# A change to a kernel

A Trainium2 kernel in Tile. Each change is traced through the code before it is run; then its result is given, and at the end why.

## The inputs

From the reference program:

~~~python
D_MODEL = 2048
BATCH = 1
SEQ = 512
DEPTH = 1
DEC_BATCH = 8
DEC_SEQ = 1
PAST_LEN = 2048
PAGE_SIZE = 128
HEAD_DIM = 128
BRANCH_WIDTH = D_MODEL // 4
POOL_WIDTH = BRANCH_WIDTH
POOL_WINDOWS = (2, 4, 8, 16)
POOL_GDIM = POOL_WIDTH // len(POOL_WINDOWS)
POOL_BUF = max(POOL_WINDOWS) - 1
DIL_PAIRS = ((128, 1), (512, 4), (2048, 16))
N_DIL = len(DIL_PAIRS)
DIL_HEADS = BRANCH_WIDTH // HEAD_DIM
DIL_WIDTH = DIL_HEADS * HEAD_DIM
MEM_LEN = 256
MEM_HEADS = 4
MEM_WIDTH = MEM_HEADS * HEAD_DIM
MIX_WIDTH = POOL_WIDTH + DIL_WIDTH + MEM_WIDTH
IN_COLS = 2 * POOL_WIDTH + 3 * N_DIL * DIL_WIDTH + DIL_WIDTH + 2 * MEM_WIDTH
BAND_BLOCK = 128
EPS = 1e-6
ATTN_SCALE = HEAD_DIM ** -0.5
kernel_name = 'hybrid_pool_dilated_memory_step'
_first_inputs = setup_inputs
_narrow_inputs = setup_inputs
~~~

The reference program's inputs, by name, type and shape:

~~~text
x_prompt: float32 [1, 512, 2048]
x_sample: float32 [8, 1, 2048]
state_pool: float32 [1, 8, 15, 512]
cache_dil_w128: float32 [1, 8, 128, 2, 4, 128]
cache_dil_w512: float32 [1, 8, 512, 2, 4, 128]
cache_dil_w2048: float32 [1, 8, 2048, 2, 4, 128]
cache_mem_kv: float32 [1, 8, 256, 2, 4, 128]
mem_prompt: float32 [1, 256, 2048]
norm_g: float32 [1, 2048]
w_in: float32 [1, 2048, 7168]
pool_w: float32 [1, 4, 128, 128]
pool_scale: float32 [1, 512]
dil_q_norm: float32 [1, 3, 128]
dil_k_norm: float32 [1, 3, 128]
mem_norm_g: float32 [1, 2048]
w_mem_kv: float32 [1, 2048, 1024]
mem_q_norm: float32 [1, 128]
mem_k_norm: float32 [1, 128]
w_out: float32 [1, 1536, 2048]
~~~

## The kernel

This version passes the check below.

~~~python
from contextlib import ExitStack
import numpy as np
import concourse.bacc as bacc
import concourse.bass as bass
import concourse.tile as tile
from concourse import bass_isa, mybir
from concourse.bass_utils import run_bass_kernel_spmd
from concourse.masks import make_identity
F32 = mybir.dt.float32
F32R = mybir.dt.float32r
AF = mybir.ActivationFunctionType
ALU = mybir.AluOpType
AX = mybir.AxisListType
RADD = bass_isa.ReduceOp.add
RMAX = bass_isa.ReduceOp.max
P = 128
D = 2048
KB = D // P
SEQ = 512
NS = 8
NT = SEQ + NS
HT = NT // 2
ML = 256
NH = 4
NG = 3
WINS = ((128, 1), (512, 4), (2048, 16))
POOLW = (2, 4, 8, 16)
EPS = 1e-6
SCALE = 128 ** -0.5
NEG = -1e30
CB_U, CB_GP, CB_QKV, CB_GD, CB_QM, CB_GM = 0, 4, 8, 44, 48, 52
NZ = 56
NM = 8
NO = 16
KO = 12
GC_X, GC_M, GC_DQ, GC_DK, GC_MQ, GC_MK, GC_PS = 0, 16, 32, 35, 38, 39, 40
NGC = 44
YORDER = (8, 9, 10, 11, 4, 5, 6, 7, 3, 2, 1, 0)
D2D = ((16, 1, 8128), (16, 7, 4672), (16, 23, 5696))
class Clock:
    LAT = 0.12
    def __init__(self):
        self.pe = 0.0
        self.free = {"act": 0.0, "dve": 0.0, "pool": 0.0, "sp": 0.0, "hbm": 0.0}
        self.last = 0.0
        self.written = {}
        self.used = {}
        self.held = []
    def after(self, ins, outs):
        t = 0.0
        for a in ins:
            t = max(t, self.written.get(a.tensor.name, 0.0))
        for a in outs:
            t = max(t, self.used.get(a.tensor.name, 0.0))
        return t
    def done(self, t, ins, outs):
        for a in ins:
            n = a.tensor.name
            self.used[n] = max(self.used.get(n, 0.0), t)
        for a in outs:
            n = a.tensor.name
            self.used[n] = max(self.used.get(n, 0.0), t)
            self.written[n] = t
        self.last = max(self.last, t)
    def use(self, eng, dur, ins, outs, shared=True):
        if eng == "pe":
            dep = max([self.written.get(a.tensor.name, 0.0) for a in ins])
            self.pe = max(self.pe, dep) + dur
            end = self.pe
            for a in ins:
                n = a.tensor.name
                self.used[n] = max(self.used.get(n, 0.0), end)
            for a in outs:
                n = a.tensor.name
                self.written[n] = max(self.written.get(n, 0.0), end + self.LAT)
                self.used[n] = max(self.used.get(n, 0.0), end)
            self.last = max(self.last, end + self.LAT)
            return
        start = max(self.free[eng], self.after(ins, outs))
        if eng == "dve" and shared and not any(a.tensor.name.startswith("ps") for a in ins):
            for s, e in self.held:
                if s <= start < e:
                    start = e
        end = start + dur
        self.free[eng] = end
        self.done(end + self.LAT, ins, outs)
    def hold(self, s, e):
        if s < self.free["dve"]:
            self.free["dve"] += e - s
        self.held = [h for h in self.held if h[1] > self.pe] + [(s, e)]
    def dma(self, nbytes, ins, outs):
        s = max(self.free["sp"], self.after(ins, outs)) + 0.57
        self.free["sp"] = s
        end = max(self.free["hbm"], s + 0.8) + nbytes / 345e3
        self.free["hbm"] = end
        self.done(end + 3.0, ins, outs)
    def backlog(self, eng):
        return self.free[eng] - self.pe
def nfree(ap):
    n = 1
    for s in ap.shape[1:]:
        n *= s
    return n
def trunk(ctx, tc, nc, I, O):
    ck = Clock()
    sb = ctx.enter_context(tc.tile_pool(name="sb", bufs=1))
    ps_m = ctx.enter_context(tc.tile_pool(name="ps_m", bufs=2, space=bass.MemoryType.PSUM))
    ps_b = ctx.enter_context(tc.tile_pool(name="ps_b", bufs=4, space=bass.MemoryType.PSUM))
    cnt = [0]
    rings = {}
    def ring(tag, bufs, name):
        old = rings.setdefault(tag, [])
        old.append(name)
        if len(old) > bufs:
            ck.used[name] = ck.used.get(old[-1 - bufs], 0.0)
    def st(shape, tag, bufs=1, dt=F32):
        cnt[0] += 1
        t = sb.tile(shape, dt, tag=tag, bufs=bufs, name=f"{tag}_{cnt[0]}")
        ring(tag, bufs, t.tensor.name)
        return t
    def row(tag, bufs):
        return st([P, NT], tag, bufs)
    def psum_m():
        cnt[0] += 1
        t = ps_m.tile([P, 2, 512], F32, tag="m", name=f"psm_{cnt[0]}")
        ring("psm", 2, t.tensor.name)
        return t
    def psum_b():
        cnt[0] += 1
        t = ps_b.tile([P, 512], F32, tag="b", name=f"psb_{cnt[0]}")
        ring("psb", 4, t.tensor.name)
        return t
    def act(out, in_, func, scale=1.0, bias=0.0, accum=None):
        kw = {} if accum is None else {"accum_out": accum}
        nc.scalar.activation(out=out, in_=in_, func=func, scale=scale, bias=bias, **kw)
        aps = [v for v in (scale, bias) if not isinstance(v, float)]
        extra = 0.093 * (len(aps) + len(kw))
        ck.use("act", nfree(out) * 0.000833 + 0.1 + extra, [in_] + aps, [out] + list(kw.values()))
    def tables():
        nc.scalar.preload_act_table_set("natural_log_exp_and_others")
        ck.free["act"] += 2.6
    def d_tt(out, in0, in1, op):
        nc.vector.tensor_tensor(out=out, in0=in0, in1=in1, op=op)
        ck.use("dve", nfree(out) * 0.00104 + 0.08, [in0, in1], [out])
    def d_stt(out, in0, scalar, in1, op0, op1):
        nc.vector.scalar_tensor_tensor(out=out, in0=in0, scalar=scalar, in1=in1, op0=op0, op1=op1)
        aps = [] if isinstance(scalar, float) else [scalar]
        ck.use("dve", nfree(out) * 0.00104 + 0.08, [in0, in1] + aps, [out])
    def d_ts(out, in0, s1, op0, s2=None, op1=None):
        kw = {"scalar2": None} if s2 is None else {"scalar2": s2, "op1": op1}
        nc.vector.tensor_scalar(out=out, in0=in0, scalar1=s1, op0=op0, **kw)
        aps = [] if isinstance(s1, float) else [s1]
        ck.use("dve", nfree(out) * 0.00075 + 0.08, [in0] + aps, [out])
    def d_copy(out, in_):
        nc.vector.tensor_copy(out, in_)
        ck.use("dve", nfree(out) * 0.001 + 0.08, [in_], [out])
    def d_red(out, in_, op, axis):
        nc.vector.tensor_reduce(out=out, in_=in_, op=op, axis=axis)
        ck.use("dve", nfree(in_) * 0.00104 + 0.08, [in_], [out], False)
    def d_ttr(out, in0, in1, op0, op1, init, accum):
        nc.vector.tensor_tensor_reduce(out=out, in0=in0, in1=in1, scale=1.0, scalar=init, op0=op0, op1=op1,
                                       accum_out=accum)
        aps = [] if isinstance(init, float) else [init]
        ck.use("dve", nfree(out) * 0.00104 + 0.1, [in0, in1] + aps, [out, accum])
    def d_recip(out, in_):
        nc.vector.reciprocal(out=out, in_=in_)
        ck.use("dve", nfree(out) * 0.0083 + 0.08, [in_], [out], False)
    def p_ar(t, op=RADD):
        nc.gpsimd.partition_all_reduce(t, t, P, op)
        ck.use("pool", nfree(t) * 0.00563 + 0.35, [t], [t])
        e = ck.free["pool"]
        ck.hold(e - nfree(t) * 0.00563 - 0.1, e - 1.15)
    def p_tt(out, in0, in1, op):
        nc.gpsimd.tensor_tensor(out=out, in0=in0, in1=in1, op=op)
        ck.use("pool", nfree(out) * 0.0021 + 0.1, [in0, in1], [out])
    def mm(out, lhsT, rhs, start, stop):
        nc.tensor.matmul(out, lhsT=lhsT, rhs=rhs, start=start, stop=stop)
        n = nfree(rhs)
        d = 2 * max(0.107, n / 1200.0) if lhsT.dtype == F32 else max(0.107, n * 0.000456 + 0.0015)
        ck.use("pe", d, [lhsT, rhs], [out])
    def tr(out, in_):
        nc.tensor.transpose(out, in_, ident)
        ck.use("pe", 0.109, [in_], [out])
    def load(out, in_, queue=None):
        (queue or nc.sync).dma_start(out=out, in_=in_)
        ck.dma(4 * P * nfree(out), [], [out])
    def store(out, in_):
        nc.sync.dma_start(out=out, in_=in_)
        ck.dma(4 * P * nfree(in_), [in_], [])
    tasks = []
    def advance(task):
        ck.last = ck.pe
        try:
            next(task[1])
        except StopIteration:
            return False
        task[0] = ck.last + 1.0
        return True
    def busy():
        return ck.backlog("dve") > 2.5 or ck.backlog("act") > 2.5
    def tick():
        budget = ck.pe + 1.2
        for task in list(tasks):
            if task[0] > ck.pe:
                continue
            if ck.pe > budget or busy():
                break
            if not advance(task):
                tasks.remove(task)
    def flush():
        n = 0
        while tasks:
            push()
            n += 1
            assert n < 2000
    free = {"tmp": 3, "sq": 2, "vt": 3, "psb": 4}
    def take(tag, n=1):
        while free[tag] < n:
            yield
        free[tag] -= n
    def give(tag, n=1):
        free[tag] += n
    def push():
        for task in list(tasks):
            if not advance(task):
                tasks.remove(task)
    def need(tag, n=1):
        for _ in range(400):
            if free[tag] >= n:
                break
            push()
        free[tag] -= n
    def spawn(gen):
        tasks.append([ck.pe, gen])
    def chain(*gens):
        for g in gens:
            yield from g
    flags = {}
    def wait_for(*keys):
        while not all(flags.get(k) for k in keys):
            yield
    ident = st([P, P], "ident")
    gains = st([P, NGC], "gains")
    gains_r = st([P, GC_PS - GC_DQ], "gains_r")
    eps_t = st([P, 1], "eps")
    warm = st([P, 1], "warm")
    masks = st([P, 512], "masks")
    pfix = st([P, 4, 4, 4], "pfix")
    zero = st([P, P], "zero")
    rs_x = row("rsx", 1)
    acc_m = st([P, 2, ML], "mx", 1)
    rs_m = acc_m[:, 0, :]
    kmem = [st([P, ML], f"kmem{h}") for h in range(NH)]
    vmem = [st([P, ML], f"vmem{h}") for h in range(NH)]
    poolw = {}
    spool = {}
    qs = st([P, NH, NG, NS], "qs")
    qms = st([P, NH, NS], "qms")
    cs = st([P, NG, NS, 2, NH], "cs")
    tail = st([P, 4, 24], "tail")
    ysm = st([P, NH, NS], "ysm")
    xh = [st([P, NT], f"xh{k}", dt=F32R) for k in range(KB)]
    xl = [st([P, NT], f"xl{k}", dt=F32R) for k in range(KB)]
    Y = {}
    QKB = 8
    VNB = 8
    def bc(ap, n):
        return ap.to_broadcast(list(ap.shape[:-1]) + [n])
    def mid(ap, n):
        return ap.unsqueeze(1).to_broadcast([ap.shape[0], n] + list(ap.shape[1:]))
    def cls(ap):
        return ap.rearrange("p (r t) -> p r t", r=4)
    def halves(ap):
        return ap.rearrange("p (s c) -> p s c", s=2)
    jobs = []
    def job(src, nkb, lhs, sections, done, wide=True):
        jobs.append((src, nkb, lhs, sections, done, wide))
        return len(jobs) - 1
    raws = []
    groups = []
    raw_t = {}
    split_t = {}
    nxt_raw = [0]
    nxt_q = [0]
    RAWB = 10
    SPREAD = 8
    SPB = 6
    FIRST = 4
    WARM = 9
    d2d_q = []
    d2d = {"rate": 0.0, "acc": 0.0}
    def build_stream():
        for k in range(KB):
            raws.append((("first", k), I["w_first"][:, FIRST * k:FIRST * k + FIRST, :]))
        for seq in groups[1:]:
            for j, k in seq:
                raws.append(((j, k), jobs[j][0][:, k:k + 4, :]))
    def emit_raw(queue=None):
        i = nxt_raw[0]
        if i >= len(raws):
            return
        nxt_raw[0] += 1
        raw_t[i] = st([P, 4, P], "wraw", RAWB)
        load(raw_t[i], raws[i][1], queue)
        d2d["acc"] += d2d["rate"]
        while d2d["acc"] >= 1.0 and d2d_q:
            o, s = d2d_q.pop(0)
            nc.sync.dma_start(out=o, in_=s)
            ck.dma(4 * o.shape[0] * nfree(o), [], [])
            d2d["acc"] -= 1.0
    def emit_split():
        i = nxt_q[0]
        if i >= len(raws):
            return
        nxt_q[0] += 1
        r = raw_t.pop(i)
        hi = st([P, 4, P], "whi", SPB, F32R)
        lo = st([P, 4, P], "wlo", SPB, F32R)
        act(hi, r, AF.Copy)
        d_tt(lo, r, hi.bitcast(F32), ALU.subtract)
        split_t[raws[i][0]] = (hi, lo)
        emit_raw()
    pend = []
    def flush_pend():
        while pend:
            pend.pop(0)[1]()
    accs = {}
    def run_jobs(seq, each=None, before=None):
        fin = [] if before else pend
        for j, q in seq:
            _, nkb, lhs, sections, done, wide = jobs[j]
            if q == 0 and wide:
                t = psum_m()
                accs[j] = [t[:, s, 0:c1 - c0] for s, (c0, c1) in enumerate(sections)]
            elif q == 0:
                need("psb", len(sections))
                accs[j] = [psum_b()[:, 0:c1 - c0] for c0, c1 in sections]
                if len(sections) == 2:
                    accs[j].append(None)
            acc = accs[j]
            whi, wlo = split_t.pop((j, q))
            for k in range(q, q + 4):
                if before:
                    before(k)
                mh, ml = lhs(k)
                for n, (w, m) in enumerate(((whi, mh), (whi, ml), (wlo, mh))):
                    for s, (c0, c1) in enumerate(sections):
                        mm(acc[s], w[:, k % 4, :], m[:, c0:c1], k == 0 and n == 0, k == nkb - 1 and n == 2)
                if each:
                    each(k)
                if k % 4 == 3:
                    emit_split()
                if flags.get("x"):
                    for p in [p for p in pend if p[0] or flags.get("mem")]:
                        pend.remove(p)
                        p[1]()
                tick()
            if q + 4 == nkb:
                fin.append((len(sections) == 2, lambda done=done, acc=acc: done(acc)))
        if before:
            pend.extend(fin)
    def run_first(prepare):
        accs = []
        for j in range(FIRST):
            if jobs[j][5]:
                t = psum_m()
                accs.append([t[:, s, 0:HT] for s in range(2)] + [t])
            else:
                need("psb", 2)
                accs.append([psum_b()[:, 0:HT] for _ in SEC] + [None])
        for k in range(KB):
            whi, wlo = split_t.pop(("first", k))
            mh, ml = xs(k)
            for n, (w, m) in enumerate(((whi, mh), (whi, ml), (wlo, mh))):
                for s, (c0, c1) in enumerate(SEC) if k == 0 else ():
                    for j in range(FIRST):
                        mm(accs[j][s], w[:, j, :], m[:, c0:c1], n == 0, False)
            for j in range(FIRST) if k else ():
                for n, (w, m) in enumerate(((whi, mh), (whi, ml), (wlo, mh))):
                    for s, (c0, c1) in enumerate(SEC):
                        mm(accs[j][s], w[:, j, :], m[:, c0:c1], False, k == KB - 1 and n == 2)
                if k == KB - 1:
                    jobs[j][4](accs[j])
            prepare(k)
    def run_last(j):
        t = psum_m()
        xr = xres.pop(j - first_o)
        o = row("tmp", 3)
        for s, (c0, c1) in enumerate(SEC):
            acc = t[:, s, 0:c1 - c0]
            for k in range(KO):
                whi, wlo = split_t[j, k - k % 4]
                mh, ml = xs(k)
                for n, (w, m) in enumerate(((whi, mh), (whi, ml), (wlo, mh))):
                    mm(acc, w[:, k % 4, :], m[:, c0:c1], k == 0 and n == 0, k == KO - 1 and n == 2)
                if k == 0:
                    flush_pend()
            d_tt(o[:, c0:c1], acc, xr[:, c0:c1], ALU.add)
            store(O["o_y"][j - first_o][:, c0:c1], o[:, c0:c1])
    def rsqrt_steps(v, n):
        w = v.shape[-1]
        yield from take("tmp", 2)
        y0 = row("tmp", 3)[:, 0:w]
        t = row("tmp", 3)[:, 0:w]
        act(t, v, AF.Ln, scale=1.0 / n, bias=eps_t)
        act(y0, t, AF.Exp, scale=-0.5)
        act(t, y0, AF.Square)
        yield
        d_stt(t, v, n * EPS, t, ALU.add, ALU.mult)
        d_stt(v, t, -3.0 * n, y0, ALU.add, ALU.mult)
        give("tmp", 2)
    def norm_task(z, w, gcol, after):
        yield from take("sq")
        sq = row("sq", 2)[:, 0:w]
        act(sq, z, AF.Square)
        yield
        p_ar(sq)
        yield
        yield from rsqrt_steps(sq, P)
        d_stt(z, z, gains_r[:, gcol - GC_DQ:gcol - GC_DQ + 1], sq, ALU.mult, ALU.mult)
        give("sq")
        yield
        after()
    memt = {}
    def mem_evac(i):
        h = i % NH
        def key(acc):
            z = kmem[h]
            d_tt(z, acc[0], rs_m, ALU.mult)
            give("psb")
            def after():
                store(O["o_mem"][0, h], z)
                flags["kmem", h] = True
            spawn(norm_task(z, ML, GC_MK, after))
        def value(acc):
            need("vt")
            z = row("vt", 3)[:, 0:ML]
            d_tt(z, acc[0], rs_m, ALU.mult)
            give("psb")
            store(O["o_mem"][1, h], z)
            def g():
                yield
                yield from take("psb")
                b = psum_b()
                for kk in range(2):
                    tr(b[:, kk * P:(kk + 1) * P], z[:, kk * P:(kk + 1) * P])
                give("vt")
                yield
                act(vmem[h], b[:, 0:ML], AF.Copy)
                give("psb")
                flags["vmem", h] = True
            spawn(g())
        return key if i < NH else value
    SEC = ((0, HT), (HT, NT))
    def evac(z, acc):
        for s, (c0, c1) in enumerate(SEC):
            d_tt(z[:, c0:c1], acc[s], rs_x[:, c0:c1], ALU.mult)
        if len(acc) > 2:
            give("psb", 2)
    qt = {}
    kt = {}
    vn = {}
    def q_first(h):
        def f(acc):
            z = row("qk", QKB)
            if acc[2] is not None:
                act(z.rearrange("p (s c) -> p s c", s=2), acc[2][:, :, 0:HT], AF.Copy)
            else:
                for s, (c0, c1) in enumerate(SEC):
                    d_copy(z[:, c0:c1], acc[s])
                give("psb", 2)
            qt[NG, h] = z
            def after():
                d_copy(qms[:, h, :], z[:, SEQ:NT])
                flags["q", NG, h] = True
            def g():
                yield from wait_for("x")
                d_tt(z, z, rs_x, ALU.mult)
                yield
                yield from norm_task(z, NT, GC_MQ, after)
            spawn(g())
        return f
    def q_evac(g, h):
        def f(acc):
            z = row("qk", QKB)
            evac(z, acc)
            qt[g, h] = z
            def after():
                d_copy(qs[:, h, g, :], z[:, SEQ:NT])
                flags["q", g, h] = True
            spawn(norm_task(z, NT, GC_DQ + g, after))
        return f
    def k_evac(g, h):
        def f(acc):
            z = row("qk", QKB)
            evac(z, acc)
            kt[g, h] = z
            def after():
                d_copy(cs[:, g, :, 0, h], z[:, SEQ:NT])
                store(O["o_kv"][g, 0, h], z[:, 0:SEQ])
                flags["k", g, h] = True
            spawn(norm_task(z, NT, GC_DK + g, after))
        return f
    kp = {}
    def blocks(z, tag, bufs):
        t = row(tag, bufs)
        for b in range(4):
            act(cls(t[:, b * P:(b + 1) * P]), cls(z[:, 0:SEQ])[:, :, 32 * b:32 * b + 32], AF.Copy)
        return t
    def v_evac(g, h):
        def f(acc):
            need("vt")
            z = row("vt", 3)
            evac(z, acc)
            def gen():
                d_copy(cs[:, g, :, 1, h], z[:, SEQ:NT])
                yield
                store(O["o_kv"][g, 1, h], z[:, 0:SEQ])
                zb = z
                if g == 0:
                    yield from take("tmp")
                    zb = blocks(z, "tmp", 3)
                    yield
                yield from take("psb")
                b = psum_b()
                for r in range(4):
                    tr(b[:, r * P:(r + 1) * P], zb[:, r * P:(r + 1) * P])
                if g == 0:
                    give("tmp")
                give("vt")
                yield
                v = row("vn", VNB)
                act(v[:, 0:SEQ], b, AF.Copy)
                give("psb")
                vn[g, h] = v
                flags["v", g, h] = True
            spawn(gen())
        return f
    def gate_evac(i, n):
        def f(acc):
            Y[i] = row(f"y{i}", 1)
            evac(Y[i], acc)
            if n:
                def gen():
                    yield
                    for k in range(i - n + 1, i + 1):
                        act(Y[k], Y[k], AF.Silu)
                        flags["gate", k] = True
                    tables()
                spawn(gen())
        return f
    def inverse_steps(z):
        yield from take("tmp")
        t = row("tmp", 3)[:, 0:SEQ]
        act(t, z, AF.Ln)
        act(t, t, AF.Exp, scale=-1.0)
        yield
        d_tt(z, z, t, ALU.mult)
        d_stt(z, z, -2.0, t, ALU.add, ALU.mult)
        give("tmp")
    def finish_y(y, o, u):
        d_tt(y, y, o, ALU.mult)
        give("psb")
        yield from inverse_steps(u)
        d_stt(y, y, -1.0, u, ALU.mult, ALU.mult)
        yield
    def mem_attn(h):
        yield from wait_for(("q", NG, h), ("kmem", h), ("vmem", h), ("gate", 8 + h))
        q = qt[NG, h]
        yield from take("psb", 2)
        a = [psum_b(), psum_b()]
        s = st([P, 1920], "S")[:, 0:1024].rearrange("p (k c) -> p k c", k=2)
        for kk in range(2):
            mm(a[kk], kmem[h][:, kk * P:(kk + 1) * P], q[:, 0:SEQ], True, True)
            yield
        m = row("mx", 1)[:, 0:SEQ]
        act(s[:, 0, :], a[0], AF.Copy)
        d_tt(m, a[1], s[:, 0, :], ALU.max)
        yield
        p_ar(m, RMAX)
        yield
        d_tt(s[:, 0, :], s[:, 0, :], m, ALU.subtract)
        d_tt(s[:, 1, :], a[1], m, ALU.subtract)
        give("psb", 2)
        yield
        act(s, s, AF.Exp, scale=SCALE)
        yield
        u = row("mx", 1)[:, 0:SEQ]
        d_tt(u, s[:, 0, :], s[:, 1, :], ALU.add)
        yield from take("psb")
        o = psum_b()
        for kk in range(2):
            mm(o, vmem[h][:, kk * P:(kk + 1) * P], s[:, kk, :], kk == 0, kk == 1)
        yield
        p_ar(u)
        yield
        yield from finish_y(Y[8 + h][:, 0:SEQ], o, u)
        flags["mattn", h] = True
    def dil_attn(h):
        yield from wait_for(*[(c, g, h) for g in range(NG) for c in "qkv"], ("gate", 4 + h))
        kp[h] = blocks(kt[0, h], "kp", 1)
        s = st([P, 1920], "S")
        wins = [(256 * b, min(64, P - 32 * b), 32 * b) for b in range(4)]
        def win(t, b):
            n, t0 = wins[b][1:]
            return cls(t)[:, :, t0:t0 + n]
        def near(b):
            o, n, _ = wins[b]
            return s[:, o:o + 4 * n].rearrange("p (r t) -> p r t", r=4)
        far = s[:, 896:1920].rearrange("p (g c) -> p g c", g=2)
        mk1 = masks[:, 0:256].rearrange("p (r t) -> p r t", r=4)
        for g in (1, 2):
            yield from take("psb")
            a = psum_b()
            for r in range(4):
                blk = slice(r * P, (r + 1) * P)
                mm(a[:, blk], kt[g, h][:, blk], qt[g, h][:, blk], True, True)
            yield
            d_tt(far[:, g - 1, :].rearrange("p (r t) -> p r t", r=4), cls(a),
                 mid(masks[:, 256 + (g - 1) * P:256 + g * P], 4), ALU.add)
            give("psb")
        for b0 in (0, 2):
            yield from take("psb")
            a = psum_b()
            for b in (b0, b0 + 1):
                n = wins[b][1]
                o = a[:, (b - b0) * 256:(b - b0) * 256 + 4 * n]
                mm(o, kp[h][:, b * P:(b + 1) * P], win(qt[0, h][:, 0:SEQ], b), True, True)
            yield
            for b in (b0, b0 + 1):
                n = wins[b][1]
                o = a[:, (b - b0) * 256:(b - b0) * 256 + 4 * n]
                d_tt(near(b), o.rearrange("p (r t) -> p r t", r=4), mk1[:, :, 0:n], ALU.add)
            give("psb")
        m = row("mx", 1)[:, 0:SEQ]
        d_tt(m, far[:, 0, :], far[:, 1, :], ALU.max)
        for b in range(4):
            d_tt(win(m, b), win(m, b), near(b), ALU.max)
        yield
        p_ar(m, RMAX)
        yield
        d_tt(far, far, mid(m, 2), ALU.subtract)
        for b in range(4):
            d_tt(near(b), near(b), win(m, b), ALU.subtract)
        yield
        act(s, s, AF.Exp, scale=SCALE)
        yield
        u = row("mx", 1)[:, 0:SEQ]
        d_tt(u, far[:, 0, :], far[:, 1, :], ALU.add)
        for b in range(4):
            d_tt(win(u, b), win(u, b), near(b), ALU.add)
        yield from take("psb")
        o = psum_b()
        for g in (1, 2):
            for r in range(4):
                blk = slice(r * P, (r + 1) * P)
                mm(o[:, blk], vn[g, h][:, blk], far[:, g - 1, blk], g == 1 and r == 0, False)
        yield
        p_ar(u)
        for b in range(4):
            mm(win(o, b), vn[0, h][:, b * P:(b + 1) * P], near(b), False, b == 3)
        yield
        yield from finish_y(Y[4 + h][:, 0:SEQ], o, u)
        flags["attn", h] = True
    units = [(kind, h, bq) for kind in "md" for h in range(NH) for bq in range(4)]
    s_k = {}
    s_v = {}
    s_at = {"k": 0, "a": 0}
    def sample_load(kind, h, bq, c):
        n = 512 if kind == "m" else 768
        t = st([P, 768], "s" + c, 2)[:, 0:n]
        load(t, I[kind + c + "s"][h, bq])
        return t
    def sample_next():
        i = s_at["k"]
        if i < len(units):
            s_at["k"] = i + 1
            s_k[i] = sample_load(*units[i], "k")
            s_v[i] = sample_load(*units[i], "v")
    def sample_scores():
        for i, (kind, h, bq) in enumerate(units):
            while i not in s_k:
                yield
            kx = s_k[i]
            ck.last = max(ck.last, ck.written[kx.tensor.name])
            yield
            bs = slice(2 * bq, 2 * bq + 2)
            if kind == "m":
                yield from wait_for(("q", NG, h))
                kv = kx.rearrange("p (b j) -> p b j", b=2)
                d_tt(kv, kv, bc(qms[:, h, bs].unsqueeze(2), ML), ALU.mult)
            else:
                yield from wait_for(*[(c, g, h) for g in range(NG) for c in "qkv"], ("gate", 4 + h))
                if bq == 0:
                    yield from sample_self(h)
                kv = kx.rearrange("p (g b j) -> p g b j", g=NG, b=2)
                d_tt(kv, kv, bc(qs[:, h, :, bs].unsqueeze(3), P), ALU.mult)
            yield
            p_ar(kx)
            yield
            s_at["a"] = i + 1
    def sample_values():
        for i, (kind, h, bq) in enumerate(units):
            while s_at["a"] <= i:
                yield
            yield from (sample_mem if kind == "m" else sample_dil)(h, bq, s_k.pop(i), s_v.pop(i))
            keep = ck.last
            sample_next()
            ck.last = keep
            if kind == "m" and h == NH - 1 and bq == 3:
                for k in range(NH):
                    yield from wait_for(("gate", 8 + k))
                    d_tt(Y[8 + k][:, SEQ:NT], Y[8 + k][:, SEQ:NT], ysm[:, k, :], ALU.mult)
                    flags["smem", k] = True
            if kind == "d" and bq == 3:
                flags["sdil", h] = True
            yield
    def sample_mem(h, bq, kx, vx):
        bs = slice(2 * bq, 2 * bq + 2)
        kv = kx.rearrange("p (b j) -> p b j", b=2)
        vv = vx.rearrange("p (b j) -> p b j", b=2)
        mx = st([P, 2], "smx", 2)
        z = st([P, 2], "sz", 2)
        y = st([P, 2], "sy", 2)
        d_red(mx, kv, ALU.max, AX.X)
        d_ts(mx, mx, -SCALE, ALU.mult)
        yield
        for b in range(2):
            act(kv[:, b, :], kv[:, b, :], AF.Exp, scale=SCALE, bias=mx[:, b:b + 1], accum=z[:, b:b + 1])
        yield
        d_recip(z, z)
        for b in range(2):
            d_ttr(vv[:, b, :], vv[:, b, :], kv[:, b, :], ALU.mult, ALU.add, 0.0, y[:, b:b + 1])
        d_tt(ysm[:, h, bs], y, z, ALU.mult)
    selfs = {}
    def sample_self(h):
        ss = st([P, NG, NS], "ss", 2)
        nself = st([P, NS], "nself", 2)
        d_tt(ss, qs[:, h], cs[:, :, :, 0, h], ALU.mult)
        yield
        p_ar(ss.rearrange("p g b -> p (g b)"))
        yield
        d_red(nself, ss.rearrange("p g b -> p b g"), ALU.max, AX.X)
        d_ts(nself, nself, -SCALE, ALU.mult)
        yield
        selfs[h] = (ss, nself)
    def sample_dil(h, bq, kx, vx):
        ss, nself = selfs[h]
        bs = slice(2 * bq, 2 * bq + 2)
        kv = kx.rearrange("p (g b j) -> p g b j", g=NG, b=2)
        vv = vx.rearrange("p (g b j) -> p g b j", g=NG, b=2)
        mx = st([P, 2], "smx", 2)
        z = st([P, 2], "sz", 2)
        zs = st([P, 2], "szs", 2)
        y = st([P, 2], "sy", 2)
        y2 = st([P, 2], "sy2", 2)
        d_red(mx, kv.rearrange("p g b j -> p b g j"), ALU.max, AX.XY)
        d_stt(mx, mx, -SCALE, nself[:, bs], ALU.mult, ALU.min)
        yield
        for b in range(2):
            act(kv[:, :, b, :], kv[:, :, b, :], AF.Exp, scale=SCALE, bias=mx[:, b:b + 1], accum=z[:, b:b + 1])
            c = 2 * bq + b
            act(ss[:, :, c], ss[:, :, c], AF.Exp, scale=SCALE, bias=mx[:, b:b + 1], accum=zs[:, b:b + 1])
        yield
        d_tt(z, z, zs, ALU.add)
        d_recip(z, z)
        d_tt(ss[:, :, bs], ss[:, :, bs], cs[:, :, bs, 1, h], ALU.mult)
        d_red(y2, ss[:, :, bs].rearrange("p g b -> p b g"), ALU.add, AX.X)
        for b in range(2):
            d_ttr(vv[:, :, b, :], vv[:, :, b, :], kv[:, :, b, :], ALU.mult, ALU.add, y2[:, b:b + 1], y[:, b:b + 1])
        d_tt(y, y, z, ALU.mult)
        ys = Y[4 + h][:, SEQ + 2 * bq:SEQ + 2 * bq + 2]
        d_tt(ys, ys, y, ALU.mult)
    def u_evac(c):
        def f(acc):
            u = row("qk", QKB)
            evac(u, acc)
            spawn(pool_task(c, u))
        return f
    def pool_task(c, u):
        w = POOLW[c]
        yield from take("vt", 2)
        uv = cls(u[:, 0:SEQ])
        cur = uv
        sh = 1
        while sh < w:
            nt_ = row("vt", 3)
            nv = cls(nt_[:, 0:SEQ])
            if sh < 4:
                d_tt(nv[:, sh:4, :], cur[:, sh:4, :], cur[:, 0:4 - sh, :], ALU.add)
                d_tt(nv[:, 0:sh, 1:P], cur[:, 0:sh, 1:P], cur[:, 4 - sh:4, 0:P - 1], ALU.add)
                d_copy(nv[:, 0:sh, 0:1], cur[:, 0:sh, 0:1])
            else:
                m = sh // 4
                d_tt(nv[:, :, m:P], cur[:, :, m:P], cur[:, :, 0:P - m], ALU.add)
                d_copy(nv[:, :, 0:m], cur[:, :, 0:m])
            cur = nv
            sh *= 2
        d_tt(cur[:, :, 0:4], cur[:, :, 0:4], pfix[:, c], ALU.mult)
        d_red(nt_[:, SEQ:NT], spool[c][:, :, 16 - w:15], ALU.add, AX.X)
        d_tt(nt_[:, SEQ:NT], nt_[:, SEQ:NT], u[:, SEQ:NT], ALU.add)
        d_stt(nt_, nt_, 1.0 / w, u, ALU.mult, ALU.subtract)
        yield
        yield from take("psb", 2)
        a = [psum_b(), psum_b()]
        for s, (c0, c1) in enumerate(SEC):
            mm(a[s][:, 0:HT], poolw[c], nt_[:, c0:c1], True, True)
        give("vt", 2)
        d_copy(cls(tail[:, c, 0:16]), uv[:, :, 124:128])
        d_copy(tail[:, c, 16:24], u[:, SEQ:NT])
        yield
        yield from wait_for(("gate", c))
        for s, (c0, c1) in enumerate(SEC):
            yv = Y[c][:, c0:c1]
            d_stt(yv, a[s][:, 0:HT], gains[:, GC_PS + c:GC_PS + c + 1], yv, ALU.mult, ALU.mult)
        give("psb", 2)
        flags["y", c] = True
        yield
    ysplit = []
    def split_y():
        slot = len(ysplit)
        i = YORDER[slot]
        ysplit.append(i)
        act(xh[slot], Y[i], AF.Copy)
        d_tt(xl[slot], Y[i], xh[slot].bitcast(F32), ALU.subtract)
    def y_ready(i):
        if i < 4:
            return flags.get(("y", i))
        a, b = (("attn", i - 4), ("sdil", i - 4)) if i < 8 else (("mattn", i - 8), ("smem", i - 8))
        return flags.get(a) and flags.get(b)
    xres = {}
    def load_res(m):
        if m < NO:
            xres[m] = row("vn", VNB)
            load(xres[m], I["xT"][m])
    def o_evac(m):
        def f(acc):
            xr = xres.pop(m)
            o = row("tmp", 3)
            for s, (c0, c1) in enumerate(SEC):
                d_tt(o[:, c0:c1], acc[s], xr[:, c0:c1], ALU.add)
            store(O["o_y"][m], o)
            if len(acc) > 2:
                give("psb", 2)
            load_res(m + 2)
        return f
    xs = lambda k: (xh[k], xl[k])
    def zjob(cb, done, wide=True):
        return job(I["w_in"][cb], KB, xs, SEC, done, wide)
    def group(*js):
        groups.append([(j, q) for q in range(0, jobs[js[0]][1], 4) for j in js])
    def mem_job(i):
        return job(I["w_mem"][i], KB, lambda k: (memt[k // 2][0][:, k % 2, :], memt[k // 2][1][:, k % 2, :]),
                   ((0, ML),), mem_evac(i), False)
    def q_job(g, h):
        return zjob(CB_QKV + g * 12 + h, q_evac(g, h))
    def k_job(g, h):
        return zjob(CB_QKV + g * 12 + 4 + h, k_evac(g, h))
    def v_job(g, h):
        return zjob(CB_QKV + g * 12 + 8 + h, v_evac(g, h))
    group(*[zjob(CB_QM + h, q_first(h), h < 2) for h in range(NH)])
    group(q_job(0, 0))
    group(k_job(0, 0))
    group(q_job(1, 0))
    first_m = len(groups)
    for i, (f, a) in enumerate(((v_job, (0, 0)), (v_job, (1, 0)), (k_job, (1, 0)), (v_job, (2, 0)))):
        j = f(*a)
        m0, m1 = mem_job(2 * i), mem_job(2 * i + 1)
        groups.append([(j, 0), (m0, 0), (m0, 4), (j, 4), (m0, 8), (m0, 12),
                       (j, 8), (m1, 0), (m1, 4), (j, 12), (m1, 8), (m1, 12)])
    first_q = len(groups)
    for h in range(NH):
        group(zjob(CB_GM + h, gate_evac(8 + h, 4 if h == 3 else 0)))
    for h in range(NH):
        group(zjob(CB_GD + h, gate_evac(4 + h, 4 if h == 3 else 0)))
    for h in range(NH):
        for g in range(NG if h else 0):
            group(v_job(g, h))
        for g in range(NG):
            if h or g == 2:
                group(q_job(g, h))
                group(k_job(g, h))
    for c in range(4):
        group(zjob(CB_GP + c, gate_evac(c, 4 if c == 3 else 0)))
    for c in (3, 2, 1, 0):
        group(zjob(CB_U + c, u_evac(c)))
    first_o = len(jobs)
    last_g = len(groups)
    for m in range(NO):
        j = job(I["w_out"][m], KO, xs, SEC, o_evac(m), m != 1)
        if m == 1:
            group(j - 1, j)
        elif m:
            group(j)
    build_stream()
    d2d_q.append((O["o_state"], I["state14"][:, 512:]))
    for i in range(0, 96, 16):
        d2d_q.append((O["o_zero"][:, i:i + 16, :], mid(zero, 16)))
    for g, (w, d) in enumerate(WINS):
        a, n, e = D2D[g]
        step = (1, 2, 2)[g]
        for b in range(NS):
            src = I[f"cache{g}"][b, 1024:].rearrange("(a n e) -> a n e", a=a, n=n)
            dst = O[f"o_cache{g}"][b].rearrange("(a n e) -> a n e", a=a, n=n)
            for i in range(0, n, step):
                d2d_q.append((dst[:, i:min(n, i + step), :], src[:, i:min(n, i + step), :]))
    RATE = len(d2d_q) / (4.0 * (last_g - first_q) + 3.0 * SPREAD)
    with tc.manual_schedule():
        nc.gpsimd.memset(zero, 0.0)
        emit_raw(nc.scalar)
        load(gains, I["gains"])
        tables()
        b = psum_b()
        for _ in range(WARM):
            mm(b[:, 0:P], zero, zero, True, True)
        xraw = {}
        def load_x(k):
            if k < KB:
                xraw[k] = row("vn", VNB)
                load(xraw[k], I["xT"][k])
        xraw[0] = row("vn", VNB)
        for c0, c1 in SEC:
            load(xraw[0][:, c0:c1], I["xT"][0][:, c0:c1])
        for k in range(1, 8):
            load_x(k)
            emit_raw()
        emit_raw()
        emit_raw()
        make_identity(nc, ident)
        nc.gpsimd.memset(eps_t, EPS)
        nc.gpsimd.memset(warm, 1.0)
        p_ar(warm)
        def prep_x(k, secs=((0, NT),)):
            if k >= KB:
                return
            r = xraw[k]
            g = gains[:, GC_X + k:GC_X + k + 1]
            for c0, c1 in secs:
                act(xh[k][:, c0:c1], r[:, c0:c1], AF.Copy, scale=g)
                d_stt(xl[k][:, c0:c1], r[:, c0:c1], g, xh[k][:, c0:c1].bitcast(F32), ALU.mult, ALU.subtract)
        def square_x(k):
            r = xraw.pop(k)
            if k == 0:
                act(rs_x, r, AF.Square)
            else:
                t = row(f"y{k % 12}", 1)
                act(t, r, AF.Square)
                d_tt(rs_x, rs_x, t, ALU.add)
            load_x(k + VNB)
        prep_x(0, (SEC[0],))
        emit_split()
        prep_x(0, (SEC[1],))
        d_ts(gains_r, gains[:, GC_DQ:GC_PS], -0.5 / P, ALU.mult)
        for k in (1, 2, 3):
            prep_x(k)
            emit_split()
            square_x(k - 1)
        def each_first(k):
            if k + 4 < KB:
                prep_x(k + 4)
                emit_split()
            elif k < KB - 1:
                emit_split()
            if k + 3 < KB:
                square_x(k + 3)
            if k + 3 == KB - 1:
                spawn(rs_task())
            if k + 3 >= KB - 1:
                tick()
        def rs_task():
            p_ar(rs_x)
            yield
            yield from rsqrt_steps(rs_x, D)
            d_ts(rs_x, rs_x, -0.5 / D, ALU.mult)
            flags["x"] = True
        def mem_prep():
            raw = {}
            def fetch(i):
                if i < 8:
                    raw[i] = row("vn", VNB)[:, 0:512].rearrange("p (a c) -> p a c", a=2)
                    load(raw[i], I["memT"][i])
            for i in range(4):
                fetch(i)
            yield
            for i in range(8):
                r = raw.pop(i)
                mh = st([P, 2, ML], f"y{i}", 1, F32R)
                if i < 4:
                    ml = st([P, 2, ML], f"y{8 + i}", 1, F32R)
                elif i < 7:
                    if i == 4:
                        mls = st([P, 3, 2, ML], "S", 1, F32R)
                    ml = mls[:, i - 4]
                else:
                    ml = st([P, 2, ML], "kp", 1, F32R)
                for s in range(2):
                    k = 2 * i + s
                    g = gains[:, GC_M + k:GC_M + k + 1]
                    act(mh[:, s, :], r[:, s, :], AF.Copy, scale=g)
                    d_stt(ml[:, s, :], r[:, s, :], g, mh[:, s, :].bitcast(F32), ALU.mult, ALU.subtract)
                if i == 0:
                    act(acc_m, r, AF.Square)
                else:
                    yield from take("tmp")
                    t = row("tmp", 3)[:, 0:512].rearrange("p (a c) -> p a c", a=2)
                    act(t, r, AF.Square)
                    d_tt(acc_m, acc_m, t, ALU.add)
                    give("tmp")
                memt[i] = (mh, ml)
                fetch(i + 4)
                ck.last = max(ck.pe, ck.written[raw[i + 1].tensor.name]) if i < 7 else ck.last
                yield
            flags["memt"] = True
            d_tt(rs_m, rs_m, acc_m[:, 1, :], ALU.add)
            yield
            p_ar(rs_m)
            yield
            yield from rsqrt_steps(rs_m, D)
            d_ts(rs_m, rs_m, -0.5 / D, ALU.mult)
            flags["mem"] = True
        def pool_consts():
            for c in range(4):
                yield from wait_for(("mattn", c))
                poolw[c] = st([P, P], f"kmem{c}")
                load(poolw[c], I["pool_w"][c])
                spool[c] = st([P, NS, 15], f"vmem{c}")
                load(spool[c], I["state_poolT"][c])
        def consts():
            load(masks, I["masks"])
            load(pfix, I["pfix"])
        def split_ready(n):
            while len(ysplit) < min(n, KO) and y_ready(YORDER[len(ysplit)]):
                split_y()
        def need_split(k):
            while len(ysplit) <= k:
                split_ready(k + 1)
                if len(ysplit) <= k:
                    push()
        for gi, seq in enumerate(groups):
            if gi == 1:
                mem_task = [ck.pe, mem_prep()]
                tasks.insert(0, mem_task)
            if gi == 2:
                consts()
                sample_next()
                sample_next()
                spawn(sample_scores())
                spawn(sample_values())
            if gi == first_m:
                d2d["rate"] = 0.0
                while not flags.get("memt"):
                    advance(mem_task)
            if gi == first_q:
                d2d["rate"] = RATE
                spawn(pool_consts())
                spawn(chain(*[mem_attn(h) for h in range(NH)], *[dil_attn(h) for h in range(NH)]))
            if gi == 0:
                run_first(each_first)
                while not flags.get("x"):
                    push()
            elif gi == last_g - 1:
                run_jobs(seq, lambda k: split_ready(k))
            elif gi == last_g:
                run_jobs(seq, lambda k: split_ready(KO), before=need_split)
                flush()
                store(O["o_cs"], cs.rearrange("p g b a h -> p (g b a h)"))
                store(O["o_tail"], tail.rearrange("p c t -> p (c t)"))
                load_res(0)
                load_res(1)
            elif gi == len(groups) - 1:
                run_last(seq[0][0])
            else:
                run_jobs(seq)
        for o, s in d2d_q:
            nc.sync.dma_start(out=o, in_=s)
def pack(inp):
    f = np.float32
    A = {}
    xp = inp["x_prompt"][0].reshape(P, 4, D).transpose(1, 0, 2).reshape(SEQ, D)
    x = np.concatenate([xp, inp["x_sample"][:, 0]], 0)
    A["xT"] = np.ascontiguousarray(x.T.reshape(KB, P, NT))
    A["memT"] = np.ascontiguousarray(inp["mem_prompt"][0].T.reshape(8, 2, P, ML).transpose(0, 2, 1, 3))
    A["w_in"] = np.ascontiguousarray(inp["w_in"][0].reshape(KB, P, NZ, P).transpose(2, 1, 0, 3))
    qm = A["w_in"][CB_QM:CB_QM + NH]
    A["w_first"] = np.ascontiguousarray(qm.transpose(1, 2, 0, 3).reshape(P, KB * NH, P))
    A["w_mem"] = np.ascontiguousarray(inp["w_mem_kv"][0].reshape(KB, P, NM, P).transpose(2, 1, 0, 3))
    A["w_out"] = np.ascontiguousarray(inp["w_out"][0].reshape(KO, P, NO, P)[list(YORDER)].transpose(2, 1, 0, 3))
    A["gains"] = np.ascontiguousarray(np.concatenate([
        inp["norm_g"][0].reshape(KB, P).T, inp["mem_norm_g"][0].reshape(KB, P).T,
        inp["dil_q_norm"][0].T, inp["dil_k_norm"][0].T,
        inp["mem_q_norm"].T, inp["mem_k_norm"].T, inp["pool_scale"][0].reshape(4, P).T], 1))
    A["pool_w"] = np.ascontiguousarray(inp["pool_w"][0])
    A["state_poolT"] = np.ascontiguousarray(inp["state_pool"][0].reshape(NS, 15, 4, P).transpose(2, 3, 0, 1))
    caches = [inp["cache_dil_w128"][0], inp["cache_dil_w512"][0], inp["cache_dil_w2048"][0]]
    for g in range(NG):
        A[f"cache{g}"] = np.ascontiguousarray(caches[g].reshape(NS, -1))
    s = np.stack([c[:, ::d] for c, (w, d) in zip(caches, WINS)])
    s = s.reshape(NG, 4, 2, P, 2, NH, P)
    s = s.transpose(4, 5, 1, 6, 0, 2, 3)
    A["dks"] = np.ascontiguousarray(s[0])
    A["dvs"] = np.ascontiguousarray(s[1])
    m = inp["cache_mem_kv"][0].reshape(4, 2, ML, 2, NH, P).transpose(3, 4, 0, 5, 1, 2)
    A["mks"] = np.ascontiguousarray(m[0])
    A["mvs"] = np.ascontiguousarray(m[1])
    t = np.arange(P)
    dl = t[None, :] - t[:, None]
    kr, kl = np.divmod(t, 32)
    qr, ql = np.divmod(np.arange(256), 64)
    dn = 4 * (ql[None, :] - kl[:, None]) + qr[None, :] - kr[:, None]
    valid = np.concatenate([(dn >= 0) & (dn <= 128), dl >= 0, (dl >= 0) & (dl % 4 == 0)], 1)
    A["masks"] = np.where(valid, 0.0, NEG).astype(f)
    n = 4 * np.arange(4)[None, :] + np.arange(4)[:, None]
    fix = np.array([w / np.minimum(w, n + 1.0) for w in POOLW], f)
    A["pfix"] = np.ascontiguousarray(np.broadcast_to(fix, (P, 4, 4, 4)))
    return A
OUTS = {
    "o_y": (NO, P, NT),
    "o_mem": (2, NH, P, ML),
    "o_kv": (NG, 2, NH, P, SEQ),
    "o_zero": (P, 96, P),
    "o_cs": (P, NG * NS * 2 * NH),
    "o_tail": (P, 4 * 24),
    "o_cache0": (NS, 127 * 1024),
    "o_cache1": (NS, 511 * 1024),
    "o_cache2": (NS, 2047 * 1024),
    "o_state": (NS, 14 * 512),
}
def unclass(a):
    return a.reshape(a.shape[:-1] + (4, P)).swapaxes(-1, -2).reshape(a.shape)
def unpack(R):
    y = R["o_y"].reshape(D, NT)
    y_prompt = np.ascontiguousarray(unclass(y[:, :SEQ]).T)[None]
    y_sample = np.ascontiguousarray(y[:, SEQ:].T)[:, None]
    tl = R["o_tail"].reshape(P, 4, 24)
    tp = tl[:, :, :16].reshape(P, 4, 4, 4).transpose(3, 2, 1, 0).reshape(16, 512)
    us = tl[:, :, 16:].transpose(2, 1, 0).reshape(NS, 1, 512)
    sp_prompt = np.ascontiguousarray(tp[1:])[None, None]
    sp_sample = np.concatenate([R["o_state"].reshape(NS, 14, 512), us], 1)[None]
    kv = unclass(R["o_kv"]).transpose(0, 4, 1, 2, 3)
    zero = R["o_zero"].reshape(1536, 2, NH, P)
    c128 = np.ascontiguousarray(kv[0, SEQ - 128:])[None, None]
    c512 = np.ascontiguousarray(kv[1])[None, None]
    c2048 = np.concatenate([zero, kv[2]], 0)[None, None]
    mem = np.ascontiguousarray(R["o_mem"].transpose(3, 0, 1, 2))[None, None]
    cs = R["o_cs"].reshape(P, NG, NS, 2, NH).transpose(1, 2, 3, 4, 0)
    sc = []
    for g, (w, d) in enumerate(WINS):
        old = R[f"o_cache{g}"].reshape(NS, w - 1, 2, NH, P)
        sc.append(np.concatenate([old, cs[g][:, None]], 1)[None])
    return (y_prompt, y_sample, sp_prompt, c128, c512, c2048, mem, sp_sample, *sc)
def kernel(**inputs):
    inp = {k: np.asarray(v) for k, v in inputs.items()}
    A = pack(inp)
    A["state14"] = np.ascontiguousarray(inp["state_pool"][0].reshape(NS, 15 * 512))
    nc = bacc.Bacc("TRN2", target_bir_lowering=False, num_devices=1, dynamic_dma_scratch_size=512)
    I = {k: nc.dram_tensor(k, v.shape, F32, kind="ExternalInput").ap() for k, v in A.items()}
    O = {k: nc.dram_tensor(k, s, F32, kind="ExternalOutput").ap() for k, s in OUTS.items()}
    with tile.TileContext(nc) as tc:
        with ExitStack() as ctx:
            trunk(ctx, tc, nc, I, O)
    r = run_bass_kernel_spmd(nc, [A], core_ids=[0])
    return unpack(r.results[0])
~~~

## The check

Each version is built for the chip and then run in the instruction-level simulator with its race detector on. The run must end, and the outputs must be finite and agree with the reference within bounds. A version can fail by a data race, a semaphore race, a deadlock, NaN or inf, wrong values, a read of memory that it has not written, or a refusal by the build. The simulator fills memory that was never written with NaN and refuses most reads of bytes that still belong to an earlier tile. Tile gives a tile its slot at its first write; tiles of one tag take their slots in the order in which the code first writes them, while other ready work may be reordered; a deadlock over slots is found when the kernel is built. The race detector takes semaphore waits and drains, with what follows from them, as order. Queue order serves between TensorE's matmuls and transposes, except in the row-tile case below; on another engine it does not order a compute instruction's write after an earlier compute instruction's read, whatever the distance. It also counts as data races, when nothing orders them, two engines on one PSUM bank and 32-partition quadrant, reads included; two matmuls from different row tiles of one tiling mode into one bank and quadrant; and two Pool instructions in which different Q7 cores both read or both write the same 16 partitions, the cores being counted from each operand's start partition. A wait on an engine's compute instruction covers its earlier compute instructions. Most reads of SBUF or PSUM bytes last written under another tensor's name are refused, padding included.

## Change 1, to the kernel above

~~~diff
--- before.py
+++ after.py
@@ -566,18 +566,33 @@
         yield
     def mem_attn(h):
         yield from wait_for(("q", NG, h), ("kmem", h), ("vmem", h), ("gate", 8 + h))
-        q = qt[NG, h]
+        q = qt[NG, h][:, 0:SEQ]
+        def split(hi, lo, t):
+            act(hi, t, AF.Copy)
+            d_tt(lo, t, hi.bitcast(F32), ALU.subtract)
+        def halfrow(i):
+            return st([P, NT], f"y{i}", 1, F32R)[:, 0:SEQ]
+        def products(o, w, kk, hi, lo, first, last):
+            for n, (i, m) in enumerate(((0, hi), (0, lo), (1, hi))):
+                mm(o, w[:, i, kk * P:(kk + 1) * P], m, first and n == 0, last and n == 2)
+        kv = st([P, 2, ML], "kp", 1, F32R)
+        split(kv[:, 0, :], kv[:, 1, :], kmem[h])
+        qh, ql = halfrow(0), halfrow(1)
+        split(qh, ql, q)
+        yield
         yield from take("psb", 2)
         a = [psum_b(), psum_b()]
         s = st([P, 1920], "S")[:, 0:1024].rearrange("p (k c) -> p k c", k=2)
         for kk in range(2):
-            mm(a[kk], kmem[h][:, kk * P:(kk + 1) * P], q[:, 0:SEQ], True, True)
+            products(a[kk], kv, kk, qh, ql, True, True)
             yield
         m = row("mx", 1)[:, 0:SEQ]
         act(s[:, 0, :], a[0], AF.Copy)
         d_tt(m, a[1], s[:, 0, :], ALU.max)
         yield
         p_ar(m, RMAX)
+        vv = st([P, 2, ML], "kp", 1, F32R)
+        split(vv[:, 0, :], vv[:, 1, :], vmem[h])
         yield
         d_tt(s[:, 0, :], s[:, 0, :], m, ALU.subtract)
         d_tt(s[:, 1, :], a[1], m, ALU.subtract)
@@ -587,10 +602,14 @@
         yield
         u = row("mx", 1)[:, 0:SEQ]
         d_tt(u, s[:, 0, :], s[:, 1, :], ALU.add)
+        sh, sl = [halfrow(0), halfrow(1)], [halfrow(2), halfrow(3)]
+        for kk in range(2):
+            split(sh[kk], sl[kk], s[:, kk, :])
+        yield
         yield from take("psb")
         o = psum_b()
         for kk in range(2):
-            mm(o, vmem[h][:, kk * P:(kk + 1) * P], s[:, kk, :], kk == 0, kk == 1)
+            products(o, vv, kk, sh[kk], sl[kk], kk == 0, kk == 1)
         yield
         p_ar(u)
         yield
~~~

### Trace

1. The diff, in order.
- Hunk 1a: `q` becomes the AP `qt[NG, h][:, 0:SEQ]`. Helpers `split`, `halfrow` (tags `y{i}`, bufs 1, F32R) and `products` are added.
- Hunk 1b: `kv` takes tag `kp`. `qh, ql` take tags `y0`, `y1`. A new yield follows.
- Hunk 1c: the score matmuls become three F32R products per `kk` into `a[kk]`.
- Hunk 1d: `vv` (tag `kp`) is split after `p_ar(m, RMAX)`.
- Hunk 2: `sh` (`y0`, `y1`) and `sl` (`y2`, `y3`) are split from `s`, with another yield. The value matmuls become six products into `o`.

2. Operands. `split` does `act(hi, t, AF.Copy)` into F32R, then `d_tt(lo, t, hi.bitcast(F32), ALU.subtract)` from SBUF. `kv[:, 0, :]` is [128,256] against `kmem[h]` [128,256], and `qh` is [128,512] against `q` [128,512]. The stationary operand is `w[:, i, kk*P:(kk+1)*P]`, 128x128 F32R, and the moving one is 512 wide. The output is 512 fp32, one 2 KiB bank, which is the Trainium skill's limit for a matmul (PSUM page). Legal.

3. Flags and values. For `a[kk]`, n=0 starts and n=2 stops. For `o`, kk=0,n=0 starts and kk=1,n=2 stops; the four between accumulate. The terms are hi·hi, hi-weight·lo and lo-weight·hi; only lo·lo is dropped, as in `run_jobs`. Each of `a[0]`, `a[1]`, `o` is its own bank, so no start clears another group. Values hold.

4. Does `kp` (one slot) collide? Its earlier owner is `memt[7]`'s `ml`, last read by mem jobs before `first_q`. `mem_attn` is spawned at `first_q` and also waits for `("gate", 8 + h)`. Inside a head, `vv` is first written after both score products were emitted. The next head's `kv` comes after the `vv` products. `dil_attn` follows in the same `chain`. Sizes are 2048 bytes against the row's 2080, so the slot does not grow. No fault.

5. Do `y0`..`y3` collide? `memt` 0..3 `mh` tiles are finished by then. `qh`, `ql` are read by the score products before `sh` reuses y0 and y1. `Y[0]`..`Y[3]` are first written in the CB_GP groups, 37 groups after the GM groups, long after the mem heads. Only columns 0:512 are written and read. Closed.

6. PSUM and counters. `take("psb", 2)` now comes after the splits, while `kv`, `qh`, `ql` are held; nobody else needs those tags then. The gives are unchanged.

7. Does the longer task disturb a ring without a counter? `qk` has `QKB = 8` and no entry in `free`. Rows in order: four `q_first`, q00, k00, q10, k10 fill it. Then q20 reuses qt[NG,0], k20 qt[NG,1], q01 qt[NG,2], k01 qt[NG,3], and the 13th, q11, reuses qt[0,0]. Nothing in `q_evac` waits for a reader; it simply calls `row("qk", QKB)` and `evac`. qt[0,0] is read in `dil_attn(0)` by `win(qt[0, h][:, 0:SEQ], b)`, behind all four mem heads in the chain. If q11's evacuation is emitted before those matmuls, its DVE write needs a slot whose release depends on instructions behind it.

8. The deadline. Time runs from GD0's start, where GM3's evacuation leaves `pend`. The groups up to q11 are GD0-3, q20, k20, v01, v11, v21, q01, k01, q11: twelve. Each has 96 matmuls of 0.120 us, 11.5 us, so 138 us. Mem-attention PE work is 12 x 0.235 = 2.8 us a head, 11 us; transposes and first dil scores add about 4. The q11 write is emitted near 154 us.

9. The chain before the change, from the clock. Each step is taken at work + 0.12 + 1.0, with no overlap: scores 2.0 + 2.0, copy/max 2.4, p_ar 4.35, subtract 2.35, exp 2.1, u with value matmuls 2.8, p_ar 4.35, finish 2.3 + 3.0. That is 27.6 us, plus about 3.6 for tick granularity over ten steps: 31 us a head, 125 for four. Adding 5 us for Silu and table load and 6 us to the last qt[0,0] read gives 136, about 20 us of slack before Pool holds and sample contention.

10. The chain after it. New first step: act 0.31 + 0.53, DVE 0.35 + 0.61, about 2.6 us with the +1. Scores fall to 3.65. The u step now carries two 512-wide splits, about 3.2, then value products 2.5 in a separate step. The `vv` split after the p_ar adds at most some 0.4. Two more tick waits add 0.7. Net is about +6 us a head, 25 over four: about 161 us before contention, against 154.

11. Could something restore the slack? `need("vt")` calls `push` only when `free["vt"]` is 0, and three rows usually suffice. HBM per group is near 3.0 us weights, 5 us cache copies and 2 us samples, under 11.5, so PE is not clearly stalled. `busy()` and `ck.held` only delay the chain further. Conversely, the passing version must meet the same deadline under the same contention, so an error of ten microseconds in this estimate is possible. The earlier read of `q` at the split helps qt[NG,h] but not qt[0,0].

12. Correction on earlier slots: k20 needs head 1's q by 72 us, q01 needs head 2's by about 120, and k01 needs head 3's by about 132. At 37-45 us a head, heads 1 and 2 fit and head 3 is close (three heads plus 5 is 116-140). qt[0,0] remains tightest.

13. Forecast. Data, operands, tags and accumulation trace clean. The one serious doubt is schedule slack: the unguarded `qk` ring gets its 13th row by PE progress, while the reader of qt[0,0] sits behind four mem heads made about 6 us longer each. By these sums the write is emitted before the last reader, a slot cycle found at build. The margin is narrow and rests on an estimated clock, so the forecast is a deadlock with moderate confidence.

Verdict before the run: it deadlocks (chance of passing: 42 in 100).

### Result

The version deadlocked.

~~~text
DeadlockException: Deadlock detected!
Tile wraw_832_5076 (needed by I-5077, InstDMACopy from kernel.py::185) is waiting for a slot of tag 'wraw' of pool 'sb' (bufs=10); all of that tag's slots are held by wraw_771_4660, wraw_775_4700, wraw_782_4747, wraw_790_4790, wraw_799_4833, wraw_805_4889, wraw_810_4925, wraw_818_4962, wraw_824_5001, wraw_827_5041.
Tile qk_829_5051 (needed by I-5052, InstTensorTensor from kernel.py::143) is waiting for a slot of tag 'qk' of pool 'sb' (bufs=8); all of that tag's slots are held by qk_166_795, qk_206_995, qk_230_1153, qk_249_1295, qk_400_2216, qk_678_4042, qk_698_4195, qk_807_4899.
If the tiles on a line above must be live at the same time, raise bufs= for their tag or give some of them another tag.
  line 1177, in kernel: with tile.TileContext(nc) as tc:
~~~

## Trying a fix

Steps 7 and 12 found this unguarded `qk` ring. `qk_829` is the 12th row, k01's, which step 12 listed; the first of the eight holders, `qk_166`, is likely `qt[NG,3]`. The longer `mem_attn` puts its last reader behind `evac`. The `wraw_832` line follows. Row writes must be counted against readers.

~~~diff
--- before.py
+++ after.py
@@ -214,5 +214,5 @@
             n += 1
             assert n < 2000
-    free = {"tmp": 3, "sq": 2, "vt": 3, "psb": 4}
+    free = {"tmp": 3, "sq": 2, "vt": 3, "psb": 4, "qk": 8}
     def take(tag, n=1):
         while free[tag] < n:
@@ -463,4 +463,5 @@
     def q_first(h):
         def f(acc):
+            need("qk")
             z = row("qk", QKB)
             if acc[2] is not None:
@@ -483,4 +484,5 @@
     def q_evac(g, h):
         def f(acc):
+            need("qk")
             z = row("qk", QKB)
             evac(z, acc)
@@ -493,4 +495,5 @@
     def k_evac(g, h):
         def f(acc):
+            need("qk")
             z = row("qk", QKB)
             evac(z, acc)
@@ -580,4 +583,5 @@
         qh, ql = halfrow(0), halfrow(1)
         split(qh, ql, q)
+        give("qk")
         yield
         yield from take("psb", 2)
@@ -653,4 +657,5 @@
             give("psb")
         m = row("mx", 1)[:, 0:SEQ]
+        give("qk", 6)
         d_tt(m, far[:, 0, :], far[:, 1, :], ALU.max)
         for b in range(4):
@@ -793,4 +798,5 @@
     def u_evac(c):
         def f(acc):
+            need("qk")
             u = row("qk", QKB)
             evac(u, acc)
@@ -828,4 +834,5 @@
         d_copy(cls(tail[:, c, 0:16]), uv[:, :, 124:128])
         d_copy(tail[:, c, 16:24], u[:, SEQ:NT])
+        give("qk")
         yield
         yield from wait_for(("gate", c))
~~~

Each of the 32 `qk` rows is now counted, and `need` pushes the tasks until an old row's last reader is emitted. Four rows return from `mem_attn`, six from each `dil_attn`, one from each `pool_task`, and every awaited head has its inputs emitted by then. No space is added. The risk is another uncounted ring, such as `vn`, whose ninth value row needs head 0's value products; six groups lie between, so the risk is small. Chance of passing: 84 in 100.

The patched version passed the check.

The run confirms the counted ring; the patched version was not run on a chip. The patch cures the fault and keeps the change. When no row is free, evacuation follows pushed task work. For "six groups lie between", five do, counted from q(1,1), whose `need` forces head 0's scores, to v(2,2), the ninth value row: k(1,1), q(2,1), k(2,1), v(0,2), v(1,2). "Must be counted" names one repair. `need` stops after 400 pushes, and `vn` still has no counter.

## Why change 1 failed

Tile keeps first writes of one tag in code order, and a slot comes free only after its tile's last use, here a read. A write emitted before the reader that must free its slot therefore closes a cycle when that reader, directly or through what it needs, is held behind the write. The message shows the waiting write and the holders of its slots; the code's order gives the rest.

The reader here is the opening split of the fourth memory head, behind three heads of the chain. Before the change the ring was just as unguarded; the heads were shorter, and that row's last readers, then the fourth head's score matmuls, were emitted in time.

On a chip. The build stops while the instructions are being ordered, so no program exists and nothing reaches a chip.

The trace in hindsight. The forecast was right. Step 7 decided it with the unguarded ring and the longer heads, but the row blamed was one too late.

Step 12, "qt[0,0] remains tightest": the held rows fit the twelfth row, waiting on head 3's q. By the step's own sums qt[0,0] may have the smaller margin, but head 3's row is reused first, by the twelfth. Step 12's own range of 116-140 already reached past its limit of about 132.

Step 13, "the reader of qt[0,0] sits behind four mem heads": this is true of qt[0,0], but the reader that blocks is behind three.

Step 5, "37 groups after the GM groups": 4 + 2 + 27 = 33 groups lie between, so `Y[0]` comes with the 34th.

Steps 9 to 11 rest on an estimated clock. The result settles that doubt for head 3; whether q(1,1) would also miss its slot without the counter was not run, and the patched version no longer depends on that estimate for `qk`.

To carry over. When a change lengthens a cooperative task that reads rows of a ring with no counter, or moves a reuse of such a row earlier, list the ring's rows in write order and compare every reuse with its last reader, the earliest reuse first. The task's opening wait counts in that budget as much as its work.
